# A change to a kernel

A Trainium2 kernel in raw Bass. Each change is traced through the code before it is run; then its result is given, and at the end why.

## The inputs

From the reference program:

~~~python
D_MODEL = 1024
BATCH = 1
SEQ = 256
DEPTH = 2
D_POOL = D_MODEL // 2
POOL_WINDOWS = (2, 4, 8, 16)
N_POOL_GROUPS = len(POOL_WINDOWS)
POOL_GROUP = D_POOL // N_POOL_GROUPS
D_ATTN = D_MODEL // 2
HEAD_DIM = 64
N_HEADS = D_ATTN // HEAD_DIM
DILATED_PATTERNS = ((128, 1), (512, 4), (2048, 16))
Q_BLOCK = 128
D_IN = D_POOL + 3 * D_ATTN
D_FF = 2816
N_EXPERTS = 8
TOP_K = 2
D_FF_EXPERT = 3584
EPS = 1e-6
N_DENSE = (DEPTH + 1) // 2
N_MOE = DEPTH // 2
D_MIX = D_MODEL
N_HEADS_A = 4
N_HEADS_B = 4
N_HEADS_C = D_MIX // HEAD_DIM - N_HEADS_A - N_HEADS_B
ROPE_DIM = HEAD_DIM // 4
ROPE_THETA = 500000.0
MOBA_BLOCK = 256
MOBA_TOPK = 3
DSA_TOPK = 256
IDX_HEADS = 8
IDX_DIM = 64
N_MOD = 9
RMS_EPS = 1e-6
NEG = -1e30
D_IN_2 = sum(SPLIT_SIZES)
_drawn_inputs = setup_inputs
def setup_inputs(seed=0):
    out = dict(first_inputs(seed))
    for name, value in second_inputs(seed + 1).items():
        if name != "x":
            out[name + "_2"] = value
    return out
def setup_inputs(seed=0):
    import zlib
    import numpy as np
    out = dict(_drawn_inputs(seed))
    spreads = {}
    factors = {'b_ada_2': 2.671, 'norm_g_2': 2.771, 'qk_g_2': 8.0, 'out_g_2': 4.263}
    for name, (base, spread) in spreads.items():
        noise = np.random.default_rng([zlib.crc32(name.encode()), seed]).standard_normal(out[name].shape)
        drawn = base * np.exp(spread * noise) if base else spread * noise
        out[name] = __import__('jax').numpy.asarray(drawn.astype(out[name].dtype))
    for name, factor in factors.items():
        out[name] = (out[name] * factor).astype(out[name].dtype)
    return out
~~~

## The kernel

This version passes the check below. Parts that the changes do not touch are left out, as marked.

~~~python
from contextlib import ExitStack
import concourse.bass as bass
import numpy as np
from concourse import mybir
P = 128
T = 256
D = 1024
KB = D // P
TT = T // P
D_FF = 2816
D_FFX = 3584
NE = 8
IDX = 8
NS = 4
TILE = 3072
# ... lines 16 to 43 left out
STREAM = [IN1, OUTP, FF, IN1, OUTP, NE * FX] + [FF, IN2, OUTP, FF] * 2
STARTS = [sum(STREAM[:i]) for i in range(len(STREAM) + 1)]
N_TILES = STARTS[-1]
IN_STAGE = (0, 3, 7, 11)
FFN_STAGE = (2, 5, 6, 9, 10, 13)
MOE_STAGE = 5
HEADS = {0: 0, 1: 2, 2: 3, 5: 6, 6: 7, 7: 9, 8: 10, 9: 11, 10: 13}
HEAD_AT = {n: i for i, n in enumerate(HEADS)}
SECOND_AT = {n: i for i, n in enumerate(n for n in HEADS if HEADS[n] in FFN_STAGE)}
# ... lines 53 to 55 left out
NORM_AFTER = {0: 2, 2: 6, 3: 8, 4: 9}
SPLITS = [STARTS[i] - (STREAM[MOE_STAGE] if i > MOE_STAGE else 0) for i in range(len(STREAM) + 1)]
# ... lines 58 to 76 left out
def build(nc, x_in, wstream, astream, crow, wpool, wrouter, vectors, consts, out):
# ... lines 78 to 83 left out
    with ctx:
# ... lines 85 to 89 left out
        w_hi, w_lo = w_parts[:, 0], w_parts[:, 1]
        ring = sb("ring", [P, NS, TILE])
# ... lines 92 to 122 left out
        ada_w = proj[:, 0:ADA_SLOTS * D // T, :].rearrange("p k t -> p (k t)").rearrange(
            "p (s n) -> p s n", s=ADA_SLOTS)
        silu_row = vtok[:, 0, 0:D]
        htok = vtok[:, :, 0:D]
        up_hi, up_lo = w_hi[:, :, 0:2 * D], w_lo[:, :, 0:2 * D]
        he_hi, he_lo = (w[:, :, 2 * D:3 * D].rearrange("p b (k c) -> p b k c", k=KB) for w in (w_hi, w_lo))
# ... lines 129 to 175 left out
        second_hi = sem("second_hi")
        second_lo = sem("second_lo")
# ... lines 178 to 276 left out
        def moe_tile(n):
            return (STARTS[MOE_STAGE] + n) % NS, 16 * ((STARTS[MOE_STAGE] + n) // NS + 1)
# ... lines 279 to 302 left out
        def unit_tile(m, u):
            i, _, _, last = UNITS[m // 2][u]
            return SPLITS[IN_STAGE[m]] + i, last
# ... lines 306 to 321 left out
        def head_part(n, half):
            if HEADS[n] in FFN_STAGE:
                return slice(half * D, (half + 1) * D)
# ... lines 325 to 328 left out
        def head_half(n, k):
            if HEADS[n] not in FFN_STAGE and n:
# ... lines 331 to 334 left out
        for stage in Y_STAGE:
            if stage == MOE_STAGE:
                continue
            for k in range(KB):
                last = k == KB - 1 or (stage not in FFN_STAGE and k % FB == FB - 1)
                done += not last
                Y_COUNT[stage, k] = (last, SPLITS[stage + 1] if stage in FFN_STAGE
                                     else SPLITS[stage] + k // FB + 1) if last else (last, done)
        block = ctx.enter_context(nc.Block())
        @block.sync
        def _(sp):
            def load(s, i):
                sp.dma_start(ring[:, s, :], wstream[i]).then_inc(tile_in[s], 16)
# ... lines 348 to 356 left out
            with nc.sync.Fori(1, rounds) as r:
                for s in range(NS):
                    sp.wait_ge(tile_used, r * NS + (s - NS + 1))
                    sp.dma_start(ring[:, s, :], wstream[bass.ds(r * NS + s, 1), :, :]
# ... lines 361 to 369 left out
        def _(pool):
# ... lines 371 to 395 left out
            def windows(m):
                pool.wait_ge(in_copied, UNITS_BEFORE[m] + 4)
                if m == 0:
                    pool.wait_ge(consts_loaded, 16 * 3)
                src = upad
                for i, step in enumerate((1, 2, 4, 8)):
                    dst = win[i % 2]
                    after(pool, "pool", nc.gpsimd.tensor_tensor(
                        dst[:, i:4, 16:16 + T], src[:, i:4, 16:16 + T],
                        src[:, i:4, 16 - step:16 - step + T], ALU.add))
                    after(pool, "pool", nc.gpsimd.tensor_scalar(
                        sq[:, i, 16:T], dst[:, i, 32:16 + T], 0.5 / step, None, ALU.mult))
                    after(pool, "pool", nc.gpsimd.tensor_tensor(
                        sq[:, i, 0:16], dst[:, i, 16:32], C("invcnt")[:, i * 16:(i + 1) * 16], ALU.mult))
                    src = dst
                nc.gpsimd.tensor_tensor(sq[:, 0:4, :], sq[:, 0:4, :], upad[:, :, 16:16 + T],
                                        ALU.subtract).then_inc(d_ready, 1)
            def ropes(m):
                n = len(PAIRS) * (m - 2)
                for i, (b, w) in enumerate(PAIRS):
                    pool.wait_ge(rot_ready, n + i + 1)
                    nc.gpsimd.tensor_tensor(proj[:, b:b + w, :], proj[:, b:b + w, :],
                                            C("cos").unsqueeze(1).broadcast_to([P, w, T]), ALU.mult)\
                        .then_inc(cos_ready, 1)
            def sticks(m):
                n = 8 * (m - 2)
                for h in range(10):
                    if h < 8:
                        pool.wait_ge(sp_ready, n + h + 1)
                        nc.gpsimd.tensor_tensor(st_d[:, h % 2, 2, :], st_d[:, h % 2, 0, :],
                                                C("strict"), ALU.mult).then_inc(spm_ready, 1)
                    if h > 1:
                        g = h - 2
                        pool.wait_ge(a_exp, n + g + 1)
                        nc.gpsimd.tensor_tensor(st_d[:, g % 2, 3, :], st_d[:, g % 2, 3, :],
                                                C("strict"), ALU.mult).then_inc(a_ready, 1)
            norm(0)
            windows(0)
            pool.wait_ge(as_ready, KB * (SPLIT_INPUTS.index("c0") + 1))
            row()
            ada_first(0)
            norm(1)
            ada_rest(0)
            norm(2)
            windows(1)
            norm(3)
            norm(5)
            pool.wait_ge(x_ready, KB * 4)
            row()
            ada_first(1)
            ada_rest(1)
            norm(6)
            ropes(2)
            sticks(2)
            pool.wait_ge(as_ready, KB * (SPLIT_INPUTS.index("c2") + 1))
            row()
            ada_first(2)
            norm(7)
            ada_rest(2)
            ada_first(3)
            norm(8)
            ada_rest(3)
            norm(9)
            ropes(3)
            sticks(3)
            norm(10)
        @block.scalar
        def _(act):
            act.wait_ge(x_loaded, 16 * 2)
            act.wait_ge(const_set, 4)
            def head(n, half, unused=True):
                stage, at = HEADS[n], head_part(n, half)
                q = SPLITS[stage]
                act.wait_ge(tile_in[STARTS[stage] % NS], 16 * (STARTS[stage] // NS + 1))
                if q >= 2 and unused:
                    act.wait_ge(split_used, q - 1)
                nc.scalar.activation(w_hi[:, q % 2, at], ring[:, STARTS[stage] % NS, at], ACT.Copy)\
                    .then_inc(head_hi, 1)
            def norm(n):
                early = n in NORM_AFTER.values()
                if n in HEADS and n and not early:
                    head(n, 0)
                    head(n, 1)
# ... lines 479 to 484 stand in the diff
                                         scale=both[:, KB + k:KB + k + 1] if n == 5 else D ** -0.5)\
# ... lines 486 to 492 stand in the diff
                                     bias=both[:, 3 * KB:3 * KB + 1] if n == 5 else V("eps")).then_inc(std_ready, 1)
                if n == 3:
                    act.wait_ge(both_squares, 1)
                    nc.scalar.activation(both[:, KB:2 * KB], both[:, 0:KB], ACT.Sqrt).then_inc(both_roots, 1)
                if n == 5:
                    final_squares(0)
                if n in HEADS:
                    if n == 0:
                        head(n, 0)
                        head(n, 1)
                    act.sem_inc(hi_ready, 1 if HEADS[n] in FFN_STAGE else 2)
                if n < 3:
                    split_input(f"n{n}", hT, h_ready, KB * n)
                elif n >= 5:
                    for k in range(KB):
                        act.wait_ge(normed, KB * (n - 5) + k + 1)
                        if k == 0:
                            act.wait_ge(mod_done, MOD_BATCH[n])
                        shift = mod[:, (n - 5) // 3, 3 * ((n - 5) % 3) * KB + k:
                                    3 * ((n - 5) % 3) * KB + k + 1]
                        nc.scalar.activation(a_hi[:, k, :], sq[:, k, :], ACT.Identity, bias=shift)\
                            .then_inc(ah_ready, 1)
                    if n == 5:
                        final_squares(4)
                if n in HEADS:
                    stage = HEADS[n]
                    if stage in FFN_STAGE:
                        second(n, 1).then_inc(hi_ready, 1)
                    else:
                        hi_tile(stage, 1)
            def final_squares(k0):
                for k in range(k0, k0 + 4):
                    nc.scalar.activation(hT[:, k, :], xT[:, k, :], ACT.Square).then_inc(final_sq, 1)
            def second(n, half):
                stage, at = HEADS[n], slice(half * D, (half + 1) * D)
                r, q = (STARTS[stage] + 1) % NS, (SPLITS[stage] + 1) % 2
                act.wait_ge(split_used, SPLITS[stage])
                act.wait_ge(tile_in[r], 16 * ((STARTS[stage] + 1) // NS + 1))
                return nc.scalar.activation(w_hi[:, q, at], ring[:, r, at], ACT.Copy)
            def split_input(name, src, ready, before):
                for k in range(KB):
                    act.wait_ge(ready, before + k + 1)
                    nc.scalar.activation(a_hi[:, k, :], src[:, k, :], ACT.Copy).then_inc(ah_ready, 1)
            def hi(stage, i, a, b):
                act.wait_ge(tile_in[(STARTS[stage] + i) % NS], 16 * ((STARTS[stage] + i) // NS + 1))
                q = SPLITS[stage] + i
                nc.scalar.activation(w_hi[:, q % 2, a:b], ring[:, (STARTS[stage] + i) % NS, a:b], ACT.Copy)\
                    .then_inc(hi_ready, 1)
            def hi_tile(stage, i):
                if i < STREAM[stage]:
                    for h in range(2):
                        hi_half(stage, i, h)
            def hi_half(stage, i, h):
                q = SPLITS[stage] + i
                if q >= 2:
                    act.wait_ge(split_used, q - 1)
                hi(stage, i, h * TILE // 2, (h + 1) * TILE // 2)
            def hi_outproj(stage):
                for i in range(2, OUTP):
                    hi_tile(stage, i)
            def in_copies(m, first=0, end=None):
                if m < 2 and not first:
                    nc.scalar.preload_act_table_set("natural_log_exp_and_others")
                stage = IN_STAGE[m]
                for n, (i, kind, at, last) in list(enumerate(UNITS[m // 2]))[first:end]:
                    bank = unit_bank(m, n)
                    wait_unit(act, m, n)
                    if kind == "v":
                        cols, (v, tt) = IN_COLS[m // 2], at
                        a, b = sum(cols[:v]), sum(cols[:v + 1])
                        nc.scalar.activation(vtok[:, tt, a:b], ps[:, bank, 0:b - a], ACT.Copy)\
                            .then_inc(in_copied, 1)
                    else:
                        if m < 2 and at < 4:
                            dst, scale = upad[:, at, 16:16 + T], 1.0
                        else:
                            isq = (4 <= at < 8) if m < 2 else (13 <= at < 17)
                            dst, scale = proj[:, at, :], (HD ** -0.5 if isq else 1.0)
                        nc.scalar.activation(dst, ps[:, bank, 0:T], ACT.Copy, scale=scale).then_inc(in_copied, 1)
                    if last:
# ... lines 573 to 718 left out
            def ffn(f, n):
                base, stage = chunks_before(f), FFN_STAGE[f]
                q0, i0 = SPLITS[stage], STARTS[stage]
                def chunk(c, r=0, last=False):
                    s, nx = (i0 + c) % NS, (i0 + c + 1) % NS
                    rt_ = 16 // NS
                    if c and not last:
                        act.wait_ge(gu_ready, r + (base + c))
                        act.wait_ge(tile_in[nx], r * rt_ + 16 * ((i0 + c + 1) // NS + 1))
                        nc.scalar.activation(w_hi[:, (q0 + c + 1) % 2, 0:UP], ring[:, nx, 0:UP], ACT.Copy)\
                            .then_inc(hi_ready, 1)
                    if last and f in NORM_AFTER:
                        act.wait_ge(gu_ready, base + c)
                        for half in range(2 if HEADS[NORM_AFTER[f]] in FFN_STAGE else 1):
# ... lines 733 to 735 left out
                    nc.scalar.activation(w_hi[:, (q0 + c) % 2, UP:TILE], ring[:, s, UP:TILE], ACT.Copy)\
# ... lines 737 to 748 left out
                for c in range(lead, n - 1):
                    chunk(c)
                    if f == 2 and c == FINAL_AT:
                        act.wait_ge(final_ss, 1)
                        nc.scalar.activation(norm_s[:, 0, :], SS[:, T:2 * T], ACT.Sqrt, scale=1.0 / D, bias=V("eps"))\
                            .then_inc(final_std, 1)
                chunk(n - 1, last=True)
            def up_hi_half(n, r, half):
                s, n_in = moe_tile(n)
                act.wait_ge(tile_in[s], r * (16 * FX // NS) + n_in)
                nc.scalar.activation(up_hi[:, n % 2, half * D:(half + 1) * D], ring[:, s, half * D:(half + 1) * D],
                                     ACT.Copy).then_inc(xup_hi, 1)
            def down_hi(n, r):
                s, n_in = moe_tile(n)
                act.wait_ge(tile_in[s], r * (16 * FX // NS) + n_in)
                nc.scalar.activation(wd_hi[:, n % 2, :], ring[:, s, UP:TILE], ACT.Copy).then_inc(xdown_hi, 1)
            def moe_first():
                act.wait_ge(split_used, SPLITS[MOE_STAGE])
# ... lines 767 to 780 left out
                nc.scalar.activation(he_hi[:, n_e % 2, 4 * half:4 * half + 4, :],
                                     ps[:, bank, :].rearrange("p (k c) -> p k c", k=4), ACT.Copy)\
                    .then_inc(xg_hi, 1)
            def moe_fast():
                def expert(n_e, r, last=False):
                    for c in range(FX):
                        n = n_e * FX + c
                        act.wait_ge(xup_done, r * FX + (n + 1))
                        act.wait_ge(xmul_ready, r * FX + (n + 1))
                        nc.scalar.activation(sg[:, n % 2, 0:P], ps[:, 4 + n % 2, 0:P], ACT.Silu)\
                            .then_inc(xsilu_ready, 1)
                        if not (last and c >= FX - 2):
                            up_hi_half(n + 2, r, 0)
                        if not (last and c == FX - 1):
                            act.wait_ge(xdown_done, r * FX + (n + 2))
                            down_hi(n + 1, r)
                        act.wait_ge(xturn_ready, r * FX + (n + 3))
                        nc.scalar.activation(hid_hi[:, n % 2, 0:CAP], ps[:, 6, 0:CAP], ACT.Copy)\
                            .then_inc(xhid_hi, 1)
                        if not (last and c >= FX - 2):
                            up_hi_half(n + 2, r, 1)
                        if n_e and c < 2:
                            act.wait_ge(xdown_done, r * FX + (n_e * FX + 2))
                            nc.scalar.activation(ye[:, c * 512:(c + 1) * 512],
                                                 ps[:, 2 * ((n_e - 1) % 2) + c, :], ACT.Copy).then_inc(ye_ready, 1)
                        for half in range(2):
                            if not last and c == GATHER[half] + 1:
                                tokens(n_e + 1, r, half, 7)
                        if n_e == 0 and c - 1 in TURN:
                            i = TURN.index(c - 1)
                            act.wait_ge(gp_ready, i + 1)
                            nc.scalar.activation(scatter[:, 2 * i:2 * i + 2, :],
                                                 ps[:, 7, :].rearrange("p (e t) -> p e t", e=2),
                                                 ACT.Copy).then_inc(gp_copied, 1)
                expert(0, 0)
                for n_e in range(1, NE - 1):
                    expert(n_e, 0)
                expert(NE - 1, 0, last=True)
                act.wait_ge(xdown_done, NE * FX + 2)
                for c in range(2):
                    nc.scalar.activation(ye[:, c * 512:(c + 1) * 512], ps[:, 2 * ((NE - 1) % 2) + c, :], ACT.Copy)\
                        .then_inc(ye_ready, 1)
            def moe():
                tokens(0, 0, 0, 6)
                tokens(0, 0, 1, 7)
                act.wait_ge(wide_ready, 1)
                is_wide = nc.scalar.value_load(wide[0:1, 0:1], min_val=0, max_val=1)
                with nc.scalar.If(is_wide == 0):
                    moe_fast()
                with nc.scalar.Else():
                    moe_wide()
            norm(0)
            mixer1(0)
            norm(1)
            ffn(0, FF)
            norm(2)
            mixer1(1)
            norm(3)
            moe_first()
            for i in range(4):
                act.wait_ge(ht_ready, i + 1)
                nc.scalar.activation(htok[:, i // 2, (i % 2) * 512:(i % 2 + 1) * 512], ps[:, 4 + i % 2, :],
                                     ACT.Copy).then_inc(ht_copied, 1)
            act.wait_ge(route_exp_in, 1)
            nc.scalar.activation(rt[:, 8, :, 0:1], rt[:, 7, :, 0:1], ACT.Exp).then_inc(route_exp, 1)
            moe()
            for l in range(2):
                norm(5 + 3 * l)
                ffn(2 + 2 * l, FF)
                norm(6 + 3 * l)
                mixer2(2 + l)
                norm(7 + 3 * l)
                ffn(3 + 2 * l, FF)
        @block.vector
        def _(dve):
            dve.wait_ge(x_loaded, 16 * 2)
            dve.wait_ge(const_set, 4)
            def head(n, half):
                at = head_part(n, half)
                r, q = STARTS[HEADS[n]] % NS, SPLITS[HEADS[n]] % 2
# ... lines 861 to 866 stand in the diff
                    e = SPLIT_INPUTS.index(f"n{n}")
                elif n < 3:
                    e = SPLIT_INPUTS.index(f"n{n}")
                if n == 5:
                    head(n, 0)
# ... lines 872 to 883 stand in the diff
                    head(0, 0)
                def scaled(k):
                    if n < 4:
                        g = V("norm_ffn" if n % 2 else "norm_mix", (n // 2) * KB + k)
                        nc.vector.scalar_tensor_tensor(hT[:, k, :], xT[:, k, :], g, norm_s[:, 1, :],
                                                       ALU.mult, ALU.mult).then_inc(h_ready, 1)
                    else:
                        by = both[:, 2 * KB + k:2 * KB + k + 1] if n == 5 else gs[:, n - 5, k:k + 1]
                        nc.vector.scalar_tensor_tensor(sq[:, k, :], xT[:, k, :], by, norm_s[:, 1, :],
                                                       ALU.mult, ALU.mult).then_inc(normed, 1)
                def rest(k):
                    dve.wait_ge(ah_ready, KB * e + k + 1)
                    if n >= 5:
                        dve.wait_ge(normed, KB * (n - 5) + k + 1)
                        at = s_at(k)
                        nc.vector.scalar_tensor_tensor(
                            a_lo[:, k, :], sq[:, k, :], mod[:, (n - 5) // 3, at:at + 1], a_hi[:, k, :],
                            ALU.add, ALU.subtract).then_inc(as_ready, 1)
                    else:
                        dve.wait_ge(h_ready, KB * n + k + 1)
                        nc.vector.tensor_tensor(a_lo[:, k, :], hT[:, k, :], a_hi[:, k, :],
                                                ALU.subtract).then_inc(as_ready, 1)
                if n == 3:
                    for k in range(KB):
                        scaled(k)
                else:
                    scaled(0)
                    for k in range(1, KB):
                        scaled(k)
                        rest(k - 1)
                        if n == 0 and k == 4:
                            head(0, 1)
                    rest(KB - 1)
                if n in HEADS:
                    stage = HEADS[n]
                    dve.wait_ge(head_lo, 2 * HEAD_AT[n] + 2)
                    if stage in FFN_STAGE:
                        dve.sem_inc(split_ready, 1)
                        lo(stage, 1, D, UP, 2 * SPLITS[stage] + 1, False)
                    else:
                        dve.sem_inc(split_ready, 2)
                        dve.sem_inc(tile_used, 1)
                        lo_tiles(stage, [1])
            def lo(stage, i, a, b, n, free):
                dve.wait_ge(hi_ready, n + 1)
                q = (SPLITS[stage] + i) % 2
                nc.vector.tensor_tensor(w_lo[:, q, a:b], ring[:, (STARTS[stage] + i) % NS, a:b],
                                        w_hi[:, q, a:b], ALU.subtract).then_inc(split_ready, 1)
                if free:
                    dve.wait_ge(split_ready, n + 1)
                    dve.sem_inc(tile_used, 1)
            def lo_tiles(stage, tiles):
                for i in tiles:
                    for h in range(2):
                        lo(stage, i, h * TILE // 2, (h + 1) * TILE // 2, 2 * (SPLITS[stage] + i) + h, h == 1)
            def residual(r, gate=None, early=None):
                for k in range(KB):
# ... lines 941 to 946 stand in the diff
                        ins = nc.vector.tensor_tensor(xT[:, k, :], xT[:, k, :], Y[:, k, :], ALU.add)
                    else:
                        ins = nc.vector.scalar_tensor_tensor(xT[:, k, :], Y[:, k, :],
                                                             hg[:, gate, k:k + 1], xT[:, k, :],
                                                             ALU.mult, ALU.add)
                    ins.then_inc(x_ready, 1)
            def softmax_units(m, masks, meanwhile=None):
                for i in range(5):
                    if i < 4:
                        u, nk, buf = 4 * m + i, P * (i % 2 + 1), sm2[i % 2]
                        s_ps = ps[:, 0:2, :].rearrange("p b (h t) -> p (b h) t", h=2)[:, :, 0:nk]
                        dve.wait_ge(s_ready, u + 1)
                        if u >= 2:
                            dve.wait_ge(pt_ready, u - 1)
                        nc.vector.tensor_tensor(buf[:, :, 0:nk], s_ps,
                                                masks[i].unsqueeze(1).broadcast_to([P, 4, nk]), ALU.add)\
                            .then_inc(s_used, 1)
                        dve.wait_ge(s_used, u + 1)
                        at = 16 * (u % 2)
                        nc.vector.tensor_reduce(small[:, at:at + 4], buf[:, :, 0:nk], AX, ALU.max, negate=True)\
                            .then_inc(max_ready, 1)
                    if i > 0:
                        u = 4 * m + i - 1
                        at = 16 * (u % 2)
                        dve.wait_ge(exp_ready, 4 * (u + 1))
                        after(dve, "dve", nc.vector.reciprocal(small[:, at + 8:at + 12], small[:, at + 4:at + 8]))
                        nk, buf = P * ((i - 1) % 2 + 1), sm2[(i - 1) % 2]
                        nc.vector.tensor_tensor(
                            buf[:, :, 0:nk], buf[:, :, 0:nk],
                            small[:, at + 8:at + 12].unsqueeze(2).broadcast_to([P, 4, nk]), ALU.mult)\
                            .then_inc(p_ready, 1)
                        if meanwhile and i < 4:
                            meanwhile(i - 1)
            def head_roots(rooted, n):
                dve.wait_ge(rooted, n)
                nc.vector.reciprocal(norm_s[0:16, 1, :], norm_s[0:16, 0, :]).then_inc(root_ready, 1)
            def cat_norm(m):
                first = CAT_FIRST[m // 2]
                e = SPLIT_INPUTS.index(f"c{m}")
                def root(g):
                    dve.wait_ge(cstd_ready, 2 * m + g + 1)
                    if m < 2:
                        after(dve, "dve", nc.vector.reciprocal(proj[:, 14 + g, :], proj[:, 14 + g, :]))
                    else:
                        nc.vector.reciprocal(sq[0:16, g, :], sq[0:16, g, :]).then_inc(root_ready, 1)
                def scaled(p):
                    k = CAT_ORDER[m // 2][p]
                    if m < 2:
                        g, by = V("cat_g", m * KB + k), proj[:, 14 + k // 4, :]
                    else:
                        g = V("out_g", (m - 2) * KB + k)
                        by = ps[:, (0, 1, 7, 6)[p // 2], (k % 2) * T:(k % 2 + 1) * T]
                        dve.wait_ge(spread_ready, KB * (m - 2) + KB // 2 + p // 2 + 1)
                    nc.vector.scalar_tensor_tensor(cat[:, k, :], cat[:, k, :], g, by,
                                                   ALU.mult, ALU.mult).then_inc(cat_ready, 1)
                def rest(p):
                    k = CAT_ORDER[m // 2][p]
                    dve.wait_ge(ah_ready, KB * e + p + 1)
                    dve.wait_ge(cat_ready, KB * m + p + 1)
                    nc.vector.tensor_tensor(a_lo[:, k, :], cat[:, k, :], a_hi[:, k, :],
                                            ALU.subtract).then_inc(as_ready, 1)
                root(0)
                for p in range(first):
                    scaled(p)
                if m < 2:
                    lo_outproj(m, 1, 0)
                for p in range(first):
                    rest(p)
                root(1)
                scaled(first)
                for p in range(first + 1, KB):
                    scaled(p)
                    rest(p - 1)
                rest(KB - 1)
                if m < 2:
                    lo_outproj(m, 1, 1)
                lo_tiles(IN_STAGE[m] + 1, range(2, OUTP))
            def lo_outproj(m, j, h):
                stage = IN_STAGE[m] + 1
                lo(stage, j, h * TILE // 2, (h + 1) * TILE // 2, 2 * (SPLITS[stage] + j) + h, h == 1)
# ... lines 1027 to 1032 left out
            def mixer2(m):
# ... lines 1034 to 1103 left out
                def softplus(h):
# ... lines 1105 to 1112 left out
                    nc.vector.tensor_tensor(st_d[:, n % 2, 1, :], st_d[:, n % 2, 0, :], z,
                                            ALU.subtract).then_inc(sp_ready, 1)
# ... lines 1115 to 1139 left out
            def ffn(f, n):
                base, stage = chunks_before(f), FFN_STAGE[f]
                q0, i0 = SPLITS[stage], STARTS[stage]
# ... lines 1143 to 1147 left out
                def chunk(c, r=0, last=False, blocks=()):
                    b = c % 2
                    if c and not last:
                        n_part = 2 * q0 + up_part(c + 1)
                        dve.wait_ge(hi_ready, r * 2 + (n_part + 1))
                        nc.vector.tensor_tensor(w_lo[:, (q0 + c + 1) % 2, 0:UP],
                                                ring[:, (i0 + c + 1) % NS, 0:UP],
                                                w_hi[:, (q0 + c + 1) % 2, 0:UP], ALU.subtract)\
                            .then_inc(split_ready, 1)
                    if last and f in NORM_AFTER:
                        for half in range(2 if HEADS[NORM_AFTER[f]] in FFN_STAGE else 1):
# ... lines 1159 to 1161 left out
                    nc.vector.tensor_tensor(w_lo[:, (q0 + c) % 2, UP:TILE], ring[:, (i0 + c) % NS, UP:TILE],
                                            w_hi[:, (q0 + c) % 2, UP:TILE], ALU.subtract)\
# ... lines 1164 to 1176 left out
                    nc.vector.tensor_tensor(hid_lo[:, b, :], hid[:, b, :], hid_hi[:, b, :], ALU.subtract)\
# ... lines 1178 to 1195 left out
            def both_norms():
                g = V("final", 0, KB)
                after(dve, "dve", nc.vector.tensor_tensor(both[:, 0:KB], g, g, ALU.mult))
                nc.vector.tensor_scalar(both[:, 0:KB], both[:, 0:KB], EPS, 1.0 / D, ALU.add, ALU.mult)\
# ... lines 1200 to 1210 left out
            def up_lo_half(n, r, half):
                s, _ = moe_tile(n)
                dve.wait_ge(xup_hi, r * (2 * FX) + (2 * n + half + 1))
                at = slice(half * D, (half + 1) * D)
                nc.vector.tensor_tensor(up_lo[:, n % 2, at], ring[:, s, at], up_hi[:, n % 2, at],
                                        ALU.subtract).then_inc(xup_lo, 1)
            def down_lo(n, r, signal):
                s, _ = moe_tile(n)
                dve.wait_ge(xdown_hi, r * FX + (n + 1))
                nc.vector.tensor_tensor(wd_lo[:, n % 2, :], ring[:, s, UP:TILE], wd_hi[:, n % 2, :],
                                        ALU.subtract).then_inc(signal, 1)
# ... lines 1222 to 1226 left out
            def moe_wide():
                dve.sem_inc(hid_wide, 2)
                dve.sem_inc(y_added, 1)
                with nc.vector.Fori(0, NE) as e:
# ... lines 1231 to 1236 left out
                    with nc.vector.Fori(0, FX // NS) as r:
                        for j in range(NS):
                            c, b = e * FX + r * NS + j, j % 2
                            dve.wait_ge(sg_wide, c + 1)
                            dve.wait_ge(tile_used, c + (STARTS[MOE_STAGE] - 1))
# ... lines 1242 to 1248 left out
                    dve.wait_ge(tile_used, e * FX + (STARTS[MOE_STAGE] + FX))
# ... lines 1250 to 1257 left out
            def tokens(n_e, r, half, bank):
                dve.wait_ge(xg_hi, r * 2 + (2 * n_e + half + 1))
                at = slice(4 * half, 4 * half + 4)
                nc.vector.tensor_tensor(he_lo[:, n_e % 2, at, :],
                                        ps[:, bank, :].rearrange("p (k c) -> p k c", k=4),
                                        he_hi[:, n_e % 2, at, :], ALU.subtract).then_inc(xg_lo, 1)
            def moe_fast():
# ... lines 1265 to 1280 left out
                def expert(n_e, r, last=False):
                    for c in range(FX):
# ... lines 1283 to 1292 left out
                        nc.vector.tensor_tensor(hid_lo[:, n % 2, 0:CAP], ps[:, 6, 0:CAP], hid_hi[:, n % 2, 0:CAP],
                                                ALU.subtract).then_inc(xhid_lo, 1)
# ... lines 1295 to 1324 left out
            def router():
# ... lines 1326 to 1349 left out
                nc.vector.tensor_tensor(d, m2, m1, ALU.subtract).then_inc(route_exp_in, 1)
# ... lines 1351 to 1390 left out
            residual(0, early=1)
# ... lines 1392 to 1402 left out
            for l in range(2):
# ... lines 1404 to 1410 left out
                residual(5 + 3 * l, 3 * l + 1, early=7 + 3 * l)
# ... lines 1412 to 1415 left out
        def _(pe):
# ... lines 1417 to 1423 left out
            def parts(stage, i, a, b):
                q = (SPLITS[stage] + i) % 2
                return w_hi[:, q, a:b], w_lo[:, q, a:b]
            def wait_half(stage, i, k):
                if k % (KB // 2) == 0:
                    pe.wait_ge(split_ready, 2 * (SPLITS[stage] + i) + k // (KB // 2) + 1)
            def wait_input(name, k):
                pe.wait_ge(as_ready, KB * SPLIT_INPUTS.index(name) + k + 1)
            def norm(n):
# ... lines 1433 to 1439 left out
                if n in HEADS:
# ... lines 1441 to 1549 left out
            def outproj(m):
                stage = IN_STAGE[m] + 1
                if m >= 2:
                    pe.wait_ge(cat_ready, KB * m + CAT_FIRST[1])
                    pe.wait_ge(split_ready, 2 * SPLITS[stage] + 2)
# ... lines 1555 to 1735 left out
            def ffn(f, n, norm_n):
                base, stage = chunks_before(f), FFN_STAGE[f]
                q0 = SPLITS[stage]
                def up(c, r=0):
# ... lines 1740 to 1743 left out
                    for k, g in [(k, g) for k in range(KB) for g in range(2)] if c < 2 else \
# ... lines 1745 to 1747 left out
                        if c == 1 and (k, g) == (0, 0):
                            pe.wait_ge(second_lo, SECOND_AT[norm_n] + 1)
# ... lines 1750 to 1804 left out
            def moe_wide():
                t0 = STARTS[MOE_STAGE]
                def up(j, c, n_in):
                    s, b = (t0 + j) % NS, j % 2
                    pe.wait_ge(tile_in[s], n_in)
                    w = ring[:, s, 0:UP].rearrange("p (k g f) -> p k g f", k=KB, g=2)
# ... lines 1811 to 1816 left out
                def down(j, c, first=False):
                    s, b = (t0 + j) % NS, j % 2
                    pe.wait_ge(hid_wide, c + 3)
                    w = ring[:, s, UP:].rearrange("p (d f) -> p d f", d=KB)
# ... lines 1821 to 1851 left out
            def moe_fast():
# ... lines 1853 to 1870 left out
                def down(n, r):
                    b, c, bank = n % 2, n % FX, 2 * (n // FX % 2)
                    pe.wait_ge(xhid_lo, r * FX + (n + 3))
                    pe.wait_ge(tile_used, r * FX + (STARTS[MOE_STAGE] + n + 1))
                    for i, (h, w) in enumerate(((hid_hi, wd_hi), (hid_hi, wd_lo), (hid_lo, wd_hi))):
                        for half in range(2):
                            ins = mm(ps[:, bank + half, :], h[:, b, 0:CAP], w[:, b, half * D // 2:(half + 1) * D // 2],
# ... lines 1878 to 1965 left out
def _ffn_tiles(wg, wu, wd):
    n = wg.shape[1] // P
    gu = np.stack([w.reshape(KB, P, n, P).transpose(2, 1, 0, 3) for w in (wg, wu)], axis=3)
    return np.concatenate([gu.reshape(n, P, 2 * D), wd.reshape(n, P, D)], axis=2)
# ... lines 1970 to 2016 left out
def kernel(**inputs):
# ... lines 2018 to 2046 left out
    astream = np.concatenate([a["w_ada_2"][l].T.reshape(MODB, P, D) for l in range(2)])
# ... lines 2048 to 2052 left out
    host = {
# ... lines 2054 to 2056 left out
        "crow": np.broadcast_to(a["c_2"].reshape(1, D), (P, D)),
# ... lines 2058 to 2070 left out
    return y.transpose(1, 0, 2).reshape(1, D, T).transpose(0, 2, 1)
~~~

## The check

Each version is built for the chip and then run in the instruction-level simulator with its race detector on. The run must end, and the outputs must be finite and agree with the reference within bounds. A version can fail by a data race, a semaphore race, a deadlock, NaN or inf, wrong values, a read of memory that it has not written, or a refusal by the build. The simulator fills memory that was never written with NaN and refuses most reads of bytes that still belong to an earlier tile.

## Change 1, to the kernel above

~~~diff
--- before.py
+++ after.py
@@ -479,6 +479,8 @@
                 if n == 5:
                     act.wait_ge(both_roots, 1)
                 for k in range(KB):
+                    if k == 6 and n in SECOND_AT and n != 5:
+                        second(n, 0).then_inc(second_hi, 1)
                     if n:
                         act.wait_ge(x_ready, KB * (n - 1 - (n == 5)) + k + 1)
                     nc.scalar.activation(sq[:, k, :], xT[:, k, :], ACT.Square,
@@ -486,7 +488,7 @@
                         .then_inc(sq_ready, 1)
                 if early and HEADS[n] not in FFN_STAGE:
                     head(n, 1)
-                if n in SECOND_AT:
+                if n == 5:
                     second(n, 0).then_inc(second_hi, 1)
                 act.wait_ge(ss_ready, norm_at(n) + 1)
                 nc.scalar.activation(norm_s[:, 0, :], SS[:, 0:T], ACT.Sqrt,
@@ -861,6 +863,12 @@
                 dve.wait_ge(head_hi, 2 * HEAD_AT[n] + half + 1)
                 nc.vector.tensor_tensor(w_lo[:, q, at], ring[:, r, at], w_hi[:, q, at], ALU.subtract)\
                     .then_inc(head_lo, 1)
+            def second_rest(n):
+                stage = HEADS[n]
+                dve.wait_ge(second_hi, SECOND_AT[n] + 1)
+                q = (SPLITS[stage] + 1) % 2
+                nc.vector.tensor_tensor(w_lo[:, q, 0:D], ring[:, (STARTS[stage] + 1) % NS, 0:D],
+                                        w_hi[:, q, 0:D], ALU.subtract).then_inc(second_lo, 1)
             def norm(n):
                 if n >= 5:
                     s_at = lambda k: 3 * ((n - 5) % 3) * KB + k
@@ -872,12 +880,8 @@
                     head(n, 1)
                 if n in (2, 6, 9):
                     head(n, 1)
-                if n in SECOND_AT:
-                    stage = HEADS[n]
-                    dve.wait_ge(second_hi, SECOND_AT[n] + 1)
-                    q = (SPLITS[stage] + 1) % 2
-                    nc.vector.tensor_tensor(w_lo[:, q, 0:D], ring[:, (STARTS[stage] + 1) % NS, 0:D],
-                                            w_hi[:, q, 0:D], ALU.subtract).then_inc(second_lo, 1)
+                if n == 5:
+                    second_rest(n)
                 dve.wait_ge(std_ready, norm_at(n) + 1)
                 after(dve, "dve", nc.vector.reciprocal(norm_s[:, 1, :], norm_s[:, 0, :]))
                 if n == 0:
@@ -941,6 +945,8 @@
                     if early and k == 6:
                         head(early, 0)
                         head(early, 1)
+                        if early in SECOND_AT:
+                            second_rest(early)
                     last, count = Y_COUNT[Y_STAGE[r], k | 1]
                     dve.wait_ge(split_used if last else y_done, count)
                     if gate is None:
~~~

### Trace

1. Hunks in order.
 - Scalar `norm`: for `n in SECOND_AT and n != 5`, `second(n, 0).then_inc(second_hi, 1)` goes into the square loop at `k == 6`. It touches `w_hi`, `ring`, `split_used`, `tile_in`, `second_hi`.
 - Scalar `norm`: the old call after the loop now runs only for `n == 5`.
 - Vector: new helper `second_rest(n)`, which waits on `second_hi`, writes `w_lo[:, q, 0:D]` and increments `second_lo`.
 - Vector `norm`: the inline block under `if n in SECOND_AT` is removed; `if n == 5: second_rest(n)` replaces it.
 - Vector `residual`: at `early and k == 6`, after two `head` calls, `if early in SECOND_AT: second_rest(early)`.

2. Membership first. `HEADS = {0: 0, 1: 2, 2: 3, 5: 6, 6: 7, 7: 9, 8: 10, 9: 11, 10: 13}` and `FFN_STAGE = (2, 5, 6, 9, 10, 13)`. Keys whose stage is an FFN stage are 1, 5, 7, 8, 10. So `SECOND_AT = {1: 0, 5: 1, 7: 2, 8: 3, 10: 4}`. Five producers on ScalarE and five on VectorE are needed.

3. ScalarE after the change: `norm(1)`, `norm(7)`, `norm(8)`, `norm(10)` call `second(n, 0)` at k = 6, and `norm(5)` after its loop. The final schedule calls `norm(5 + 3 * l)` and `norm(7 + 3 * l)`, hence 5, 7, 8, 10 for l = 0, 1, with `norm(1)` before. `second_hi` reaches 1, 2, 3, 4, 5 in that order. ScalarE keeps all five.

4. Does the new wait in `residual(0, early=1)` close a cycle with ScalarE? VectorE at k = 6 has issued the updates for k = 0 to 5, each with `ins.then_inc(x_ready, 1)`, so `x_ready` reaches 6. ScalarE's squares for k = 0 to 5 need `KB * 0 + k + 1`, at most 6. The insertion stands before the k = 6 wait for 7, so `second(1, 0)` does not need the update that VectorE holds back. No cycle between those two.

5. `second(1, 0)` also waits `split_used >= SPLITS[2]`, the end of the output projection. The old stream already asked `residual` for `Y_COUNT[Y_STAGE[r], k | 1]` at k = 6; with k | 1 = 7 this is the last block, whose count is `SPLITS[stage] + k // FB + 1`. `FB` is left out. If the 8 blocks sit three to a 3072-column tile, 7 // 3 + 1 = 3 tiles, the whole projection. The new wait is then the same completion asked slightly earlier. The PE body of `outproj` is partly left out, so its independence from the residual's last two blocks is not fully shown, but nothing printed makes it wait for `x_ready`.

6. Memory of that early write: stage 2's second tile uses slot (SPLITS[2] + 1) % 2. `second` writes `w_hi` only after `split_used` covers every split tile of the earlier stages, and `second_rest` writes `w_lo` only after `second_hi`. So PE's last reads of the slot are complete before either write. The ring source is guarded by `tile_in[r]` in `second`, transitively for VectorE. VectorE's `ALU.subtract` takes SBUF operands on the same partitions, as the removed block did. This closes.

7. `norm(7)` and `norm(10)`: ScalarE waits `KB * (n - 1) + k + 1`, so 49 to 54 for n = 7, k = 0 to 5. The printed `residual(5 + 3 * l, 3 * l + 1, early=7 + 3 * l)` gives early = 7 and early = 10. Blocks 0 to 5 are signalled before the k = 6 pause, so the argument of step 4 repeats. For `norm(5)` both sides keep their former place.

8. `norm(8)` remains. Who writes `w_lo[:, q, 0:D]` for stage 10's second tile, and who raises `second_lo` the fourth time? In VectorE's `norm(8)` the block is gone, since the replacement tests `n == 5`. The only other call of the new helper is in `residual`, for an `early` in `SECOND_AT`. An `early=8` would be required.

9. Could a left-out residual call carry `early=8`? `NORM_AFTER = {0: 2, 2: 6, 3: 8, 4: 9}` puts norm 8's heads inside `ffn(3)`: the branch `if last and f in NORM_AFTER` loops `for half in range(2 if HEADS[NORM_AFTER[f]] in FFN_STAGE else 1)`, and HEADS[8] = 10 is an FFN stage, so both halves go there on each engine. `residual` with `early=8` would run `head(early, 0)` and `head(early, 1)` again, adding two to `head_lo` beyond `2 * HEAD_AT[n] + 2` and making the later waits premature. The bodies at lines 1159 to 1161 and 1404 to 1410 are left out, but the heads of 8 are placed by `NORM_AFTER` and those of 1, 7, 10 by `early`; the two sets are disjoint. The helper name is new and the diff adds only two call sites, so no left-out line calls it. Norm 8 has lost its VectorE half.

10. Count `second_lo`: 1 after `residual(0, early=1)`, 2 after `norm(5)`, 3 after the residual with early = 7. Then `norm(8)` adds none. PE's `ffn` has at c = 1, (k, g) = (0, 0): `pe.wait_ge(second_lo, SECOND_AT[norm_n] + 1)`. For `ffn(4)`, whose stage is `FFN_STAGE[4]` = 10 = `HEADS[8]`, the value asked is 3 + 1 = 4. The semaphore stands at 3.

11. Can the next increment rescue it? It belongs to `second_rest(10)` in `residual(8, 4, early=10)`, at k = 6. VectorE must first finish `ffn(4)`, its residual, `norm(9)` and `mixer2(3)`. Y of stage 10 comes from PE; `Y_COUNT` for an FFN stage asks `SPLITS[stage + 1]` on the last blocks, and that count needs PE past its second tile. ScalarE's `second(10, 0)` also waits `split_used >= SPLITS[13]`. PE is stopped on tile 1 of stage 10, so nothing reaches there. The wait is never met on any schedule.

12. Does anything else fail before? The missing low half would be unread data, but PE stops at the semaphore before reading it, so stale weights never reach a sum. VectorE's `norm(8)` does still issue `lo(stage, 1, D, UP, ...)`, columns 1024 to 2047, guarded by `hi_ready`; this is disjoint from 0:D. It may release the tile later without covering 0:D, which matters only beyond the stall.

13. Weighing: the moved accesses for 1, 7 and 10 close through `x_ready` up to block 5 and `split_used`. The uncovered member 8 is certain on every schedule: PE waits for `second_lo` 4, VectorE waits for PE's results, and the run is forecast to hang in `ffn(4)`.

Verdict before the run: it deadlocks (chance of passing: 4 in 100).

### Result

The version deadlocked.

~~~text
DeadlockException: Deadlock detected!
simulate(): machine quiescent with 40 timeline(s) still parked — deadlock:
  core 0 I-10660: parked on SemWait { wait: SyncWait { sync_type: semaphore, id: 139, ant_name: Some("sg_ready"), wait_mode: sem_ge_imm, wait_value: Some(68), wait_reg: None }, receive_overhead_ns: 11 }
  core 0 I-28909: parked on SemWait { wait: SyncWait { sync_type: semaphore, id: 130, ant_name: Some("second_lo"), wait_mode: sem_ge_imm, wait_value: Some(4), wait_reg: None }, receive_overhead_ns: 29 }
~~~

## Trying a fix

Steps 8 to 10 found this fault: `second_lo` parked at 4 is PE's `SECOND_AT[8] + 1` in `ffn(4)`. The parked `sg_ready` 68 is likely its consequence, chunk 1 after three FFNs of 22. VectorE's `norm(8)` must again supply its half.

~~~diff
--- before.py
+++ after.py
@@ -881,5 +881,5 @@
                 if n in (2, 6, 9):
                     head(n, 1)
-                if n == 5:
+                if n in (5, 8):
                     second_rest(n)
                 dve.wait_ge(std_ready, norm_at(n) + 1)
~~~

`second_rest(8)` returns to its old place in `norm(8)`, so `second_lo` counts 1 to 5 in the order 1, 5, 7, 8, 10. ScalarE's `second(8, 0)` needs only x blocks 0 to 5 and PE's finished stage 9, so no cycle shows. The remaining risk is a fault of the second early write in `residual(8, 4, early=10)`, which the stall hid; its waits match those of norm 7, which ran. Chance of passing: 93 in 100.

The patched version passed the check.

The run confirms that the returned call completes the `second_lo` sequence and that norm 10's early write passes too; the patched version was not run on a chip. It cures the fault and keeps ScalarE's early `second(8, 0)`; norm 8's VectorE half stays at its old place. The forecast's "needs only x blocks 0 to 5" and stage 9 is too narrow: `second` also has `act.wait_ge(tile_in[r], ...)`. The reading of `sg_ready` rested on the left-out `chunks_before`.

## Why change 1 failed

The rule comes from the code: each value that PE waits for on `second_lo` needs its own increment, one for every member of `SECOND_AT`. Before the change, the VectorE block in `norm` stood under `if n in SECOND_AT`, the same test as its ScalarE partner, so no member could be missed. A chip would hang too, because the fourth increment, `second_rest(10)`, stands behind results that PE gives only after its wait for 4; not run there.

The trace in hindsight. The forecast was right. Steps 8 to 10 decided it, and step 11 rightly rules out rescue by norm 10.

Step 5 rested on the left-out `FB` and `outproj` body. Step 9 argued around the left-out lines 1159 to 1161 and 1404 to 1410. It did not name lines 1412 to 1415, also left out, where the residual before norm 8 would stand if VectorE follows ScalarE's order. Step 12 took `UP` as 2048.

The parked wait on `second_lo` settles the doubt whether a left-out call served norm 8. It also shows that the earlier placements for norms 1 and 7 did not stall the run. The patched version keeps those and norm 10's and passes, so the doubt of step 5 is settled for the simulator.

To carry over. When a block guarded by a set of cases is split over several call sites, list every member of the set and find its new call site, then compare each wait with the count that the semaphore can reach before that wait is passed. The final count is not enough: four increments stand in the code of change 1, but the fourth comes behind the wait for 4. Members served by a different early path, such as norm 8 through `NORM_AFTER`, are the ones to look for.
